# A change to a kernel

A Trainium2 kernel in Tile for eight cores. Each change is traced through the code before it is run; then its result is given, and at the end why.

## The inputs

From the reference program:

~~~python
D_MODEL = 1024
BATCH = 1
SEQ = 2048
DEPTH = 1
DEC_BATCH = 1
DEC_SEQ = 256
PAST_LEN = 128
DA_HEADS = 4
DA_HEAD_DIM = 64
DA_V_DIM = 2 * DA_HEAD_DIM
DA_WIDTH = DA_HEADS * DA_V_DIM
RW_WIDTH = D_MODEL - DA_WIDTH
RW_HEAD = 64
RW_HEADS = RW_WIDTH // RW_HEAD
DECAY_LORA = 64
ICLR_LORA = 64
GATE_LORA = 128
D_FF = 4 * D_MODEL
ROPE_THETA = 10000.0
Q_BLOCK = 128
NORM_EPS = 1e-6
LN_X_EPS = 64e-5
DA_QK_COLS = DA_HEADS * 2 * DA_HEAD_DIM
DA_COLS = 2 * DA_QK_COLS + DA_WIDTH
RW_COLS = 3 * RW_WIDTH + DECAY_LORA + ICLR_LORA + GATE_LORA
IN_COLS = DA_COLS + RW_COLS
kernel_name = "hymba_diffattn_birwkv7_encoder"
_first_inputs = setup_float32
_narrow_inputs = setup_float32
~~~

The reference program's inputs, by name, type and shape, before any split over the cores:

~~~text
x_prompt: bfloat16 [1, 2048, 1024]
x_sample: bfloat16 [1, 256, 1024]
norm1_g: bfloat16 [1, 1024]
w_in: bfloat16 [1, 1024, 3328]
q_norm_g: bfloat16 [1, 64]
k_norm_g: bfloat16 [1, 64]
lam_q1: bfloat16 [1, 64]
lam_k1: bfloat16 [1, 64]
lam_q2: bfloat16 [1, 64]
lam_k2: bfloat16 [1, 64]
subln_g: bfloat16 [1, 128]
mu_prev: bfloat16 [1, 1792]
mu_next: bfloat16 [1, 1792]
w0: bfloat16 [1, 2, 512]
w_up: bfloat16 [1, 2, 64, 512]
a0: bfloat16 [1, 2, 512]
a_up: bfloat16 [1, 2, 64, 512]
g_up: bfloat16 [1, 128, 512]
k_k: bfloat16 [1, 512]
k_a: bfloat16 [1, 512]
r_k: bfloat16 [1, 8, 64]
ln_x_g: bfloat16 [1, 512]
ln_x_b: bfloat16 [1, 512]
w_out: bfloat16 [1, 1024, 1024]
norm2_g: bfloat16 [1, 1024]
w_ff1: bfloat16 [1, 1024, 4096]
w_ff2: bfloat16 [1, 4096, 1024]
~~~

## The kernel

This version passes the check below. Parts that the changes do not touch are left out, as marked.

~~~python
import math
from contextlib import ExitStack
import numpy as np
import concourse.bass as bass
from concourse import mybir
from concourse.kernels.custom_comms.mesh import (
    tile_mesh_allgather_device,
    tile_mesh_alltoall_device,
)
F32 = mybir.dt.float32
BF = mybir.dt.bfloat16
FH = mybir.dt.float16
AF = mybir.ActivationFunctionType
OP = mybir.AluOpType
AX = mybir.AxisListType
GROUPS = [list(range(8))]
SHARD = ("core_a", "core_b", "hbm")
CDEC = math.exp(-0.5)
T = 2304
SEGS = [(0, 512), (512, 512), (1024, 512), (1536, 512), (2048, 256)]
def input_shard_spec():
    return {}
# ... lines 23 to 56 left out
def kernel(tc, ins, outs, dbg=None):
    nc = tc.nc
    pid = nc.sync.partition_id()
    es = ExitStack()
    es.enter_context(tc.block(schedule_with_timeline_sim=True))
    def dump(name, ap):
        if dbg is not None:
            dbg(nc, name, ap)
# ... lines 65 to 69 left out
    V = nc.vector
    A = nc.scalar
    G = nc.gpsimd
    PE = nc.tensor
    SY = nc.sync
    PEE = mybir.EngineType.PE
    E2 = (slice(0, 64), slice(64, 128))
    base = es.enter_context(tc.tile_pool(name="base", bufs=1))
    psum = es.enter_context(tc.tile_pool(name="psum", bufs=1, space=bass.MemoryType.PSUM))
    def ps(tag, dt=F32, n=512):
        nb = {"s": 3, "pv": 1, "ra": 2, "rb": 2}[tag]
        return psum.tile([128, n], dt, tag=tag, bufs=nb, name="ps_" + tag)
    early = tc.alloc_tile_pool(name="early", bufs=1, side="right")
    am = tc.alloc_tile_pool(name="am", bufs=1)
    mid = tc.alloc_tile_pool(name="mid", bufs=1)
    e0 = tc.alloc_tile_pool(name="e0", bufs=1)
    xp = e0.tile([128, 2, 1024], BF, name="xp")
    xs = e0.tile([38, 1024], BF, name="xs")
    x_pr = ins["x_prompt"][0]
    x_sm = ins["x_sample"][0]
    p128 = pid * 128
    p64 = pid * 64
    p32 = pid * 32
    SY.dma_start(out=xp[:, 0, :], in_=x_pr[bass.ds(p128, 128), :])
    g1b = e0.tile([128, 1024], BF, name="g1b")
    SY.dma_start(out=g1b[:], in_=ins["norm1_g"][0].partition_broadcast(128))
    SY.dma_start(out=xp[:, 1, :], in_=x_pr[bass.ds(p128 + 1024, 128), :])
    SY.dma_start(out=xs[0:32, :], in_=x_sm[bass.ds(p32, 32), :])
    cfh = base.tile([128, 256], FH, name="cfh")
    SY.dma_start(out=cfh[:], in_=cfh_d[:, :])
    for j, (src, off) in enumerate(
        (
            (x_pr, (p128 + 2047) % 2048),
            (x_pr, p128 + 1023),
            (x_sm, (p32 + 255) % 256),
            (x_pr, p128 + 128),
            (x_pr, (p128 + 1152) % 2048),
            (x_sm, (p32 + 32) % 256),
        )
    ):
        SY.dma_start(out=xs[32 + j : 33 + j, :], in_=src[bass.ds(off, 1), :])
    perm = cfh[:, 0:128]
    idh = cfh[:, 128:256]
    colb = base.tile([128, 16], BF, name="colb")
    colb2 = base.tile([128, 4], BF, name="colb2")
    V.memset(colb[:, 0:5], 0.0)
    hmk = base.tile([128, 6], F32, name="hmk")
    with nc.allow_non_contiguous_dma("columns"):
        SY.dma_start(out=hmk[:], in_=hm_d[bass.ds(pid, 1), :].partition_broadcast(128))
        for j, nm in ((1, "mu_prev"), (2, "mu_next")):
            src = ins[nm][0]
            SY.dma_start(out=colb2[:, j - 1 : j + 2 : 2], in_=src[1536:1792].rearrange("(j c) -> c j", j=2))
    w = ins["w_in"][0]
    def wload(name, parts, pool=None):
        n = sum(p[1] for p in parts)
        t_ = (pool or early).tile([128, 8, n], BF, name=name)
        o = 0
        for off, c in parts:
            SY.dma_start(out=t_[:, :, o : o + c], in_=w[:, bass.ds(off, c)].rearrange("(k p) c -> p k c", p=128))
            o += c
        return t_
    w_l = wload("w_l", [(3072, 256)], e0)
    w_rk = wload("w_rk", [(pid * 64 + 1536, 64), (pid * 64 + 2048, 64)])
    w_vv = wload("w_vv", [(pid * 64 + 2560, 64)])
    w_qk = wload("w_qk", [(pid * 64, 64), (pid * 64 + 512, 64)])
    cbf = base.tile([128, 128 + 128 + 64 + 640 + 512], BF, name="cbf")
    SY.dma_start(out=cbf[:], in_=cbf_d[:, :])
    rowt = base.tile([16, 128], BF, name="rowt")
    with nc.allow_non_contiguous_dma("rows"):
        for o_, nm in ((0, "mu_prev"), (3, "mu_next")):
            SY.dma_start(out=rowt[o_ : o_ + 3, 0:64], in_=ins[nm][0][0:1536].rearrange("(a c) -> a c", a=3)[:, bass.ds(p64, 64)])
        SY.dma_start(out=rowt[6:7, 0:64], in_=ins["q_norm_g"][:, :])
        SY.dma_start(out=rowt[7:8, 0:64], in_=ins["k_norm_g"][:, :])
        SY.dma_start(out=rowt[8:10, 0:64], in_=ins["w0"][0][:, bass.ds(p64, 64)])
        SY.dma_start(out=rowt[10:12, 0:64], in_=ins["a0"][0][:, bass.ds(p64, 64)])
        SY.dma_start(out=rowt[12:13, 0:64], in_=ins["k_k"][:, bass.ds(p64, 64)])
        SY.dma_start(out=rowt[13:14, 0:64], in_=ins["k_a"][:, bass.ds(p64, 64)])
        SY.dma_start(out=rowt[14:15, 0:64], in_=ins["r_k"][0][bass.ds(pid, 1), :])
    wup = base.tile([128, 2, 64], BF, name="wup")
    SY.dma_start(out=wup[0:64, :, :], in_=ins["w_up"][0][:, :, bass.ds(p64, 64)].rearrange("d r c -> r d c"))
    SY.dma_start(out=wup[64:128, :, :], in_=ins["a_up"][0][:, :, bass.ds(p64, 64)].rearrange("d r c -> r d c"))
    w_vd = wload("w_vd", [((pid // 2) * 128 + 1024, 128)])
    colf = base.tile([128, 32], F32, name="colf")
    V.memset(colf[:, 21:22], 1e-6)
# ... lines 154 to 168 left out
    rope = early.tile([128, 2, 2048], FH, name="rope")
    SY.dma_start(out=rope[:], in_=cs_d[:, :, :])
    gup = base.tile([128, 64], BF, name="gup")
    SY.dma_start(out=gup[:], in_=ins["g_up"][0][:, bass.ds(p64, 64)])
    lnb_ = base.tile([128, 2, 64], BF, name="lnb_")
    SY.dma_start(out=lnb_[:, 0, :], in_=ins["ln_x_g"][0][bass.ds(p64, 64)].partition_broadcast(128))
    SY.dma_start(out=lnb_[:, 1, :], in_=ins["ln_x_b"][0][bass.ds(p64, 64)].partition_broadcast(128))
    lamb = base.tile([128, 4, 64], BF, name="lamb")
    for j, nm in enumerate(("lam_q1", "lam_k1", "lam_q2", "lam_k2")):
        SY.dma_start(out=lamb[:, j, :], in_=ins[nm][0].partition_broadcast(128))
    def cf(j, r=slice(0, 128)):
        return colf[r, j : j + 1]
    A.preload_act_table_set("natural_log_exp_and_others")
    def rs_pow(out, in_, epsj, rows=slice(0, 128), tmp=None):
        tmp = out if tmp is None else tmp
        A.activation(out=tmp, in_=in_, func=AF.Ln, bias=cf(epsj, rows))
        A.activation(out=out, in_=tmp, func=AF.Exp, scale=-0.5)
    def sigm(out, in_):
        A.activation(out=in_, in_=in_, func=AF.Ln, bias=1.0)
        A.activation(out=out, in_=in_, func=AF.Exp, scale=-1.0)
    hTA = early.tile([128, 8, 8, 128], FH, name="hTA")
    hTB = early.tile([128, 8, 8, 128], FH, name="hTB")
    hTs = early.tile([128, 8, 256], FH, name="hTs")
    hmA = e0.tile([128, 8, 128], FH, name="hmA")
    hmB = e0.tile([128, 8, 128], FH, name="hmB")
    hmS = e0.tile([128, 8, 32], FH, name="hmS")
    hmC = e0.tile([128, 8, 6], FH, name="hmC")
    hb = e0.tile([128, 3, 1024], FH, name="hb")
    st = e0.tile([128, 8], F32, name="st")
    sqj = e0.tile([128, 1024], F32, name="sqj")
    def norm_tile(ti):
        n = 128 if ti < 2 else 38
        src = xp[:, ti, :] if ti < 2 else xs[:]
        A.activation(out=sqj[:n, :], in_=src, func=AF.Square, scale=1.0 / 32, accum_out=st[:n, ti : ti + 1])
        rs_pow(st[:n, 3 + ti : 4 + ti], st[:n, ti : ti + 1], 21, slice(0, n))
        V.scalar_tensor_tensor(out=hb[:n, ti, :], in0=src, scalar=st[:n, 3 + ti : 4 + ti], in1=g1b[:n, :], op0=OP.mult, op1=OP.mult)
        for q in range(2):
            pt = ps(("ra", "rb")[q], FH, 4 * n)
            for k in range(4):
                PE.transpose(pt[:, k * n : k * n + n], hb[:n, ti, (q * 4 + k) * 128 : (q * 4 + k + 1) * 128], idh[:n, :n])
            ks = slice(q * 4, q * 4 + 4)
            pv = pt[:].rearrange("p (k n) -> p k n", k=4)
            cp = V.tensor_copy if q == 0 else A.copy
            if ti == 0:
                cp(out=hmA[:, ks, :], in_=pv)
            elif ti == 1:
                cp(out=hmB[:, ks, :], in_=pv)
            else:
                cp(out=hmS[:, ks, :], in_=pv[:, :, 0:32])
                cp(out=hmC[:, ks, :], in_=pv[:, :, 32:38])
    norm_tile(0)
    tile_mesh_allgather_device(tc, hTA[:], hmA[:], "R p k f -> S p R k f", replica_groups=GROUPS)
    norm_tile(1)
    tile_mesh_allgather_device(tc, hTB[:], hmB[:], "R p k f -> S p R k f", replica_groups=GROUPS)
    norm_tile(2)
    V.tensor_copy(out=rowt[0:15, 64:128], in_=rowt[0:15, 0:64])
# ... lines 225 to 229 left out
    def mucoef(a, b):
        V.tensor_copy(out=colf[:, 1 + 2 * a : 1 + 2 * b], in_=colb2[:] if a == 2 else colb[:, 1:5])
        V.tensor_tensor(out=colf[:, 16 + a : 16 + b], in0=colf[:, 1 + 2 * a : 1 + 2 * b : 2], in1=colf[:, 2 + 2 * a : 2 + 2 * b : 2], op=OP.add)
        V.tensor_scalar(out=colf[:, 16 + a : 16 + b], in0=colf[:, 16 + a : 16 + b], scalar1=-1.0, scalar2=1.0, op0=OP.mult, op1=OP.add)
# ... lines 234 to 240 left out
    lg = mid.tile([128, 8, 2, 292], FH, name="lg")
    ml = e0.tile([128, 2, 292], FH, name="ml")
    zl = e0.tile([128, 2, 296], FH, name="zl")
    G.memset(zl[:], 0.0)
    for j in range(2):
# ... lines 246 to 259 left out
        le = e0.tile([128, 292], F32, tag="le", name="le")
# ... lines 261 to 264 left out
        else:
            A.activation(out=le[:], in_=m_, func=AF.Exp, scale=-1.0)
            sigm(m_, le[:])
    tile_mesh_allgather_device(tc, lg[:], ml[:], "R p j f -> S p R j f", replica_groups=GROUPS)
    tile_mesh_allgather_device(tc, hTs[:].rearrange("p k (r f) -> p k r f", r=8), hmS[:], "R p k f -> S p k R f", replica_groups=GROUPS)
    dm = mid.tile([128, 6, 128], FH, name="dm")
    V.memset(dm[:], 0.0)
# ... lines 272 to 277 left out
    dv = mid.tile([64, 3, 65], FH, name="dv")
    cm = mid.tile([64, 65], FH, name="cm")
# ... lines 280 to 285 left out
    Z = {}
    for nm, rows in (("rk", 128), ("v", 64)):
        Z[nm] = mid.tile([rows, 2312], FH, name="z_" + nm)
        for c in (0, 2050, 2308):
            G.memset(Z[nm][:, c : c + 2], 0.0)
    gss = mid.tile([128, 256], FH, name="gss")
    vt = mid.tile([128, 18, 64], BF, name="vt")
    qaug = am.tile([128, T], FH, name="qaug")
    kaug = am.tile([128, T], FH, name="kaug")
# ... lines 295 to 297 left out
    vda = am.tile([128, 18, 130], BF, name="vda")
    G.memset(vda[:, :, 128:129], 1.0)
    y0 = mid.tile([128, 18, 64], BF, name="y0")
    reff = mid.tile([128, T], BF, name="reff")
    pq_ = mid.tile([128, 36, 192], BF, name="pq_")
    V.memset(pq_[:, :, 0:128], 0.0)
    gS = mid.tile([128, 36], F32, name="gS")
    bon = mid.tile([128, 18], F32, name="bon")
    bonm = mid.tile([128, 18], F32, name="bonm")
    zal = mid.tile([128, 36, 64], BF, name="zal")
    zst = mid.tile([128, 36, 64], BF, name="zst")
    oa = [base.tile([128, 8, 192], BF, name="oa%d" % t) for t in range(2)]
    osm = base.tile([32, 8, 192], BF, name="osm")
    osw = base.tile([128, 2, 64], BF, name="osw")
    e0.release()
    el = tc.alloc_tile_pool(name="el", bufs=1)
    tr = tc.alloc_tile_pool(name="tr", bufs=1)
    def ow(b):
        return (0, b - 4) if 4 <= b < 12 else (1, b if b < 4 else b - 8)
    def as_seg(ap, i):
        return ap.rearrange("p (r f) -> p r f", r=4) if i < 4 else ap
    def seg_rhs(i, k):
        if i < 2:
            return hTA[:, 4 * i : 4 * i + 4, k, :]
        if i < 4:
            return hTB[:, 4 * i - 8 : 4 * i - 4, k, :]
        return hTs[:, k, :]
    def seg_l(i, rows):
        if i < 2:
            return lg[rows, 4 * i : 4 * i + 4, 0, 0:128]
        if i < 4:
            return lg[rows, 4 * i - 8 : 4 * i - 4, 0, 130:258]
        return lg[rows, :, 0, 260:292]
    def proj(wt, i, n, m, tag="s"):
        pt = ps(tag)
        for k in range(8):
            PE.matmul(as_seg(pt[:m, :n], i), wt[:, k, :], seg_rhs(i, k), start=(k == 0), stop=(k == 7))
        return pt
    def zoff(i):
        return 2 + SEGS[i][0] + (2 if i == 4 else 0)
    def inproj(i):
        s0, n = SEGS[i]
        for j, (nm, wt, m) in enumerate((("rk", w_rk, 128), ("v", w_vv, 64))):
            pt = proj(wt, i, n, m, ("ra", "rb")[j])
            A.copy(out=Z[nm][:, zoff(i) : zoff(i) + n], in_=pt[:m, :n])
    QB = 1
    def qkproj(i):
        s0, n = SEGS[i]
        pq = proj(w_qk, i, n, 128)
        sq = early.tile([128, 512], BF, tag="qsqk", name="qsqk", bufs=QB)
# ... lines 348 to 350 left out
        lnv = early.tile([128, 512], F32, tag="qyr", name="qyr", bufs=QB)
        rs_pow(lnv[:, :n], pss[:, :n], 21)
        xn = early.tile([128, 512], FH, tag="qxn", name="qxn", bufs=QB)
# ... lines 354 to 357 left out
        t1 = early.tile([128, 512], FH, tag="qkk", name="qkk", bufs=QB)
# ... lines 359 to 361 left out
        SY.dma_start(out=qaug[0:64, s0 : s0 + n], in_=t1[0:64, :n])
        SY.dma_start(out=kaug[0:64, s0 : s0 + n], in_=t1[64:128, :n])
# ... lines 364 to 377 left out
    def tt(nm, dt=FH, n=512, bufs=None):
        return el.tile([128, n], dt, tag=nm, name=nm, bufs=bufs)
    def elem(i):
# ... lines 381 to 383 left out
        N = slice(0, n)
# ... lines 385 to 439 left out
        ra = tr.tile([128, 2, n], BF, tag="RA%d" % i, name="RA")
        bt = tr.tile([128, n], BF, tag="Bt%d" % i, name="Bt")
        kt = tr.tile([128, n], BF, tag="Kt%d" % i, name="Kt")
# ... lines 443 to 461 left out
    def evac(out, in_):
        evac_n[0] += 1
        if evac_n[0] % 8 in (1, 4, 6):
            V.tensor_copy(out=out, in_=in_)
        else:
            A.copy(out=out, in_=in_)
    def rwbatch(groups):
# ... lines 469 to 471 left out
        def scores(g):
            ra, bt, kt = g["ra"], g["bt"], g["kt"]
            t_ = g["n"]
            g["RH"] = tr.tile([128, 2, 2, 128], BF, tag="RH%d" % t_, name="RH")
            g["TK"] = tr.tile([128, 2, 2, 2, 64], BF, tag="TK%d" % t_, name="TK")
            g["S"] = tr.tile([128, 2, 2, 192], BF, tag="S%d" % t_, name="Sb")
            g["X"] = [tr.tile([128, 2, 192], BF, tag="L%d1%d" % (t_, d), name="Xb") for d in range(2)]
# ... lines 479 to 493 left out
                    V.tensor_tensor(out=g["S"][:, bi, d, :], in0=sc[:, 0:192], in1=mask[d][:, 0:192], op=OP.mult)
# ... lines 495 to 507 left out
        def makv(g):
            bk = [ps("ra"), ps("rb")]
            for bi in range(2):
                for d in range(2):
                    for e in range(2):
                        er = E2[e]
                        PE.matmul(bk[e][er, (bi * 2 + d) * 64 : (bi * 2 + d) * 64 + 64], g["S"][er, bi, d, 128:192], vt[er, g["gb"] + bi, :], start=True, stop=True)
            for e in range(2):
                er = E2[e]
                evac(g["RH"][er, :, :, 64:128], bk[e][er, 0:256].rearrange("p (b d c) -> p b d c", b=2, d=2))
        def level(g, lv):
# ... lines 519 to 521 left out
            nx = [tr.tile([128, 2, 192], BF, tag="L%d%d%d" % (g["n"], lv % 2, p), name="Lv") for p in range(2)]
            with tc.manual_schedule(engines={PEE}):
                for bi in range(2):
                    for u in range(2):
                        for p in range(2):
                            d, e = (u, p) if lv % 2 == 0 else (p, u)
                            X, XT, TT_, XTT = cur[bi, d, e]
# ... lines 529 to 551 left out
        def tx(g):
            bk = [ps("ra"), ps("rb")]
            for bi in range(2):
                for d in range(2):
                    for e in range(2):
                        er = E2[e]
                        PE.matmul(bk[e][er, (bi * 2 + d) * 128 : (bi * 2 + d) * 128 + 128], g["cur"][bi, d, e], g["RH"][er, bi, d, :], start=True, stop=True)
            g["WU"] = tr.tile([128, 2, 2, 128], BF, tag="WU%d" % g["n"], name="WU")
            for e in range(2):
                er = E2[e]
                evac(g["WU"][er, :, :, :], bk[e][er, 0:512].rearrange("p (b d c) -> p b d c", b=2, d=2))
# ... lines 563 to 590 left out
                    dr = E2[d]
                    f0 = gb * 2 + e if d == 0 else lo + hi - 1 - ((gb + 1) * 2 + e)
                    dst = pq_[dr, f0 : f0 + 3 : 2, d * 64 : d * 64 + 64 + (128 - 64 * d)]
                    if d == 0:
                        dst = pq_[dr, f0 : f0 + 3 : 2, :].rearrange("p s (q c) -> p s q c", c=64)[:, :, 0:3:2, :]
                    else:
                        dst = pq_[dr, f0 : f0 + 3 : 2, 64:192].rearrange("p s (q c) -> p s q c", c=64)
                    evac(dst, bk[e][dr, 128:384].rearrange("p (q s c) -> p s q c", q=2, s=2))
                rr = ra[:, 0, gi * 256 : gi * 256 + 256].rearrange("p (b f) -> p b f", b=2)[:, :, e * 64 : e * 64 + 64]
                ro = reff[:, gb * 128 : gb * 128 + 256].rearrange("p (b f) -> p b f", b=2)[:, :, e * 64 : e * 64 + 64]
                V.tensor_tensor(out=ro, in0=bk[e][:, 0:128].rearrange("p (b f) -> p b f", b=2), in1=rr, op=OP.add)
                er = E2[e]
                evac(y0[er, gb : gb + 2, :], bk[e][er, 384:512].rearrange("p (b c) -> p b c", b=2))
        return [
            [lambda g=g: scores(g)] + [lambda g=g, lv=lv: level(g, lv) for lv in range(5)] + [lambda g=g: makv(g), lambda g=g: level(g, 5), lambda g=g: tx(g), lambda g=g: pqy(g)]
            for g in st_
        ]
    def chain(lo, hi, a, b):
        if a == lo:
            G.memset(zst[:, lo, :], 0.0)
        for s in range(a, b):
            pz = ps("ra")
            with tc.manual_schedule(engines={PEE}):
                PE.matmul(pz[:, 0:64], idb, pq_[:, s, 128:192], start=True, stop=False)
                PE.matmul(pz[:, 0:64], pq_[:, s, 0:128], zst[:, s, :], start=False, stop=True)
            V.tensor_scalar(out=zst[:, s + 1, :], in0=pz[:, 0:64], scalar1=gS[:, s : s + 1], scalar2=None, op0=OP.mult)
    def align(lo, hi, a, b):
        V.tensor_copy(out=zal[0:64, a:b, :], in_=zst[0:64, a:b, :])
        r0 = lo + hi - 1 - a
        r1 = lo + hi - 1 - b
        rev = slice(r0, None if r1 < 0 else r1, -1)
        A.copy(out=zal[64:128, a:b, :], in_=zst[64:128, rev, :])
    pre = {}
    def prep(b0, nb):
        pg = ps("ra")
        for b in range(nb):
            if b0 + b < 8:
                lh = lg[:, b0 + b, 1, 0:128]
            elif b0 < 16:
                lh = lg[:, b0 + b - 8, 1, 130:258]
            else:
                lh = gss[:, b * 128 : b * 128 + 128]
            PE.matmul(pg[:, b * 64 : b * 64 + 64], lh, gup[:], start=True, stop=True)
        bs = slice(b0, b0 + nb)
        def t3(tag, bufs=None):
            return el.tile([128, nb, 64], BF, tag=tag, name="pre_" + tag, bufs=bufs)
        pgs = t3("ea")
        A.copy(out=pgs[:], in_=pg[:, : nb * 64].rearrange("p (b c) -> p b c", c=64))
        vbg = t3("r2", 2)
        pgg = t3("k2", 2)
        G.tensor_tensor(out=vbg[:], in0=vt[:, bs, :], in1=bon[:, bs].unsqueeze(2).broadcast_to([128, nb, 64]), op=OP.mult)
        G.tensor_tensor(out=vbg[:], in0=vbg[:], in1=bonm[:, bs].unsqueeze(2).broadcast_to([128, nb, 64]), op=OP.add)
        G.tensor_tensor(out=vbg[:], in0=vbg[:], in1=lnb_[:, 1, :].unsqueeze(1).broadcast_to([128, nb, 64]), op=OP.add)
        G.tensor_tensor(out=vbg[:], in0=vbg[:], in1=pgs[:], op=OP.mult)
        G.tensor_tensor(out=pgg[:], in0=pgs[:], in1=lnb_[:, 0, :].unsqueeze(1).broadcast_to([128, nb, 64]), op=OP.mult)
        pre[b0] = (vbg, pgg)
    def post(b0, nb):
        vbg, pgg = pre[b0]
        pz = ps("rb")
        for b in range(nb):
            for e in range(2):
                c = (b0 + b) * 2 + e
                PE.matmul(pz[E2[e], b * 64 : b * 64 + 64], reff[:, c * 64 : c * 64 + 64], zal[:, c, :], start=True, stop=True)
        bs = slice(b0, b0 + nb)
        y = el.tile([128, nb, 64], F32, tag="sg", name="py")
        V.tensor_tensor(out=y[:], in0=pz[:, : nb * 64].rearrange("p (b c) -> p b c", c=64), in1=y0[:, bs, :], op=OP.add)
        s_ = el.tile([128, 32], F32, tag="a_", name="pst", bufs=2)
        y2 = el.tile([128, nb, 64], F32, tag="lc", name="py2")
        A.activation(out=y2[:], in_=y[:], func=AF.Square, scale=0.125)
        V.tensor_reduce(out=s_[:, 8 : 8 + nb], in_=y2[:], axis=AX.X, op=OP.add)
        V.tensor_tensor(out=y[:], in0=y[:], in1=pgg[:], op=OP.mult)
        rs_pow(s_[:, 16 : 16 + nb], s_[:, 8 : 8 + nb], 23)
        V.tensor_tensor(out=y[:], in0=y[:], in1=s_[:, 16 : 16 + nb].unsqueeze(2).broadcast_to([128, nb, 64]), op=OP.mult)
        oo = oa[ow(b0)[0]][:, ow(b0)[1] : ow(b0)[1] + nb, 128:192] if b0 < 16 else osw[:]
        V.tensor_tensor(out=oo, in0=y[:], in1=vbg[:], op=OP.add)
        if b0 == 16:
            for b in range(2):
                for s4 in range(4):
                    SY.dma_start(out=osm[:, b * 4 + s4, 128:192], in_=osw[s4 * 32 : s4 * 32 + 32, b, :])
    tl = {}
    def hp(f, *args):
        with tc.high_priority():
            return f(*args)
    inproj(0)
    inproj(1)
    qkproj(0)
    vproj(0)
    qkproj(1)
    vproj(1)
    inproj(2)
    inproj(3)
    tl[0] = hp(elem, 0)
    qkproj(2)
    vproj(2)
    tl[3] = hp(elem, 3)
    qkproj(3)
    vproj(3)
    inproj(4)
    G.tensor_copy(out=gss[:].rearrange("p (r f) -> p r f", r=8), in_=lg[:, :, 1, 260:292])
    qkproj(4)
    vproj(4)
    for i in (4, 1, 2):
        tl[i] = hp(elem, i)
    early.release()
    wo_p = tc.alloc_tile_pool(name="wo_p", bufs=1, side="right")
    w_o = wo_p.tile([128, 8, 1024], BF, name="w_o")
    SY.dma_start(out=w_o[:], in_=ins["w_out"][0].rearrange("(k p) c -> p k c", p=128))
    rp = [wo_p.tile([128, 8, 192], BF, name="rp%d" % t) for t in range(2)]
    rsm = wo_p.tile([32, 8, 192], BF, name="rsm")
    attp = tc.alloc_tile_pool(name="attp", bufs=1, side="right")
    def attn(q0, nq, k0, nk, kb0):
        nqb = nq // 128
        nkc = (nk + 511) // 512
        kc = min(nk, 512)
        nkt = nk // 128
        st = {}
        def p1(qb, c):
            if not st:
                st["mx"] = attp.tile([128, 4, 4], F32, tag="mx", name="mx", bufs=2)
            pt = ps("s")
            PE.matmul(pt[:, :kc], qaug[:, q0 + qb * 128 : q0 + qb * 128 + 128], kaug[:, k0 + c * 512 : k0 + c * 512 + kc], start=True, stop=True)
            V.tensor_reduce(out=st["mx"][:, qb, c : c + 1], in_=pt[:, :kc], axis=AX.X, op=OP.max)
        def p1e():
            nmh = attp.tile([128, 4], FH, tag="nmh", name="nmh", bufs=2)
            V.tensor_reduce(out=nmh[:, :nqb], in_=st["mx"][:, :nqb, :nkc], axis=AX.X, op=OP.max, negate=True)
            pm = ps("pv")
            for qb in range(nqb):
                PE.matmul(pm[64:65, qb * 128 : qb * 128 + 128], nmh[:, qb : qb + 1], idh, start=True, stop=True)
            A.copy(out=qaug[64:65, q0 : q0 + nq], in_=pm[64:65, :nq])
        def p2(k):
            if k == 0:
                st["P"] = attp.tile([128, 16, 512], BF, tag="P", name="P", bufs=2)
            pt = ps("s")
            PE.matmul(pt[:, :nq], kaug[:, k0 + k * 128 : k0 + k * 128 + 128], qaug[:, q0 : q0 + nq], start=True, stop=True)
            A.activation(out=st["P"][:, k, :nq], in_=pt[:, :nq], func=AF.Exp)
        ql = 128 if nk > 256 else 32
        def pv(qi):
            po = ps("pv")
            for k in range(nkt):
                PE.matmul(po[:ql, 0:129], st["P"][:, k, qi * ql : qi * ql + ql], vda[:, kb0 + k, 0:129], start=(k == 0), stop=(k == nkt - 1))
            rc = attp.tile([128, 1], F32, tag="rc", name="rc", bufs=4)
            V.reciprocal(out=rc[:ql, :], in_=po[:ql, 128:129])
            qb = q0 // 128 + qi
            oo = oa[ow(qb)[0]][:, ow(qb)[1], 0:128] if nk > 256 else osm[:, qi, 0:128]
            A.activation(out=oo, in_=po[:ql, 0:128], func=AF.Copy, scale=rc[:ql, :])
        return (
            [lambda qb=qb, c=c: p1(qb, c) for qb in range(nqb) for c in range(nkc)],
            p1e,
            [lambda k=k: p2(k) for k in range(nkt)],
            [lambda qi=qi: pv(qi) for qi in range(nq // ql)],
        )
    sa = attn(2048, 256, 2048, 256, 16)
    ga = [attn(g * 512, 512, 0, 2048, 0) for g in (1, 2, 0, 3)]
    def att_prog():
        for f in sa[0] + [sa[1]] + sa[2] + sa[3]:
            f()
        yield
        for j, f in enumerate(ga[0][0]):
            f()
            if j % 2 == 1:
                yield
        ga[0][1]()
        for g in range(4):
            for j in range(16):
                ga[g][2][j]()
                if g < 3:
                    ga[g + 1][0][j]()
                if g > 0 and j in (1, 3, 5, 7):
                    ga[g - 1][3][j // 2]()
                if j == 15 and g < 3:
                    ga[g + 1][1]()
                yield
        for f in ga[3][3]:
            f()
    ap_ = att_prog()
    def att(n):
        for _ in range(n):
            next(ap_, None)
    order = [(0, 0), (3, 1), (0, 1), (3, 0), (4, 0), (1, 0), (2, 1), (1, 1), (2, 0)]
    start = [0, 1, 3, 5, 10, 11, 13, 15, 20]
    after = {
        1: [(chain, 0, 32, 0, 4)],
        3: [(chain, 0, 32, 4, 8)],
        4: [(chain, 32, 36, 32, 35), (align, 32, 36, 32, 36), (prep, 16, 2), (post, 16, 2)],
        6: [(chain, 0, 32, 8, 12)],
        7: [(prep, 4, 4), (prep, 8, 4)],
        8: [(chain, 0, 32, 12, 24), (align, 0, 32, 8, 24), (post, 4, 4), (post, 8, 4), (prep, 0, 4), (prep, 12, 4), (chain, 0, 32, 24, 31), (align, 0, 32, 0, 8), (align, 0, 32, 24, 32)],
    }
    progs = {}
    for step in range(30):
        for gidx, (i, gi) in enumerate(order):
            k = step - start[gidx]
            if k < 0 or k >= 10:
                continue
            if k == 0:
                progs[gidx] = rwbatch([(gidx, i, gi, tl[i])])[0]
            hp(progs[gidx][k])
            if k == 9:
                for a_ in after.get(gidx, ()):
                    hp(*a_)
        if step >= 2:
            att(3)
    tr.release()
    with tc.high_priority():
        post(0, 4)
        post(12, 4)
    el.release()
    mid.release()
    tile_mesh_alltoall_device(tc, rsm[:], osm[:], "R p S c -> S p R c", replica_groups=GROUPS)
    tile_mesh_alltoall_device(tc, rp[0][:], oa[0][:], "R p S c -> S p R c", replica_groups=GROUPS)
    att(100)
    tile_mesh_alltoall_device(tc, rp[1][:], oa[1][:], "R p S c -> S p R c", replica_groups=GROUPS)
    wf = tc.alloc_tile_pool(name="wf", bufs=1)
    u2 = wf.tile([128, 32, 288], BF, name="u2")
    w1t = {c: wf.tile([128, 8, 1024], BF, name="w1_%d" % c) for c in (1, 2)}
    h2T = wf.tile([128, 8, 288], FH, name="h2T")
    x1 = wf.tile([128, 3, 1024], F32, name="x1")
    xr = wf.tile([128, 3, 1024], BF, name="xr")
    wfb = tc.alloc_tile_pool(name="wfb", bufs=1)
    w1t[0] = wfb.tile([128, 8, 1024], BF, name="w1_0")
    g2b = wfb.tile([128, 1024], BF, name="g2b")
    sub = wfb.tile([128, 128], BF, name="sub")
    sm = wfb.tile([128, 64], F32, name="sm")
    SY.dma_start(out=sub[:], in_=ins["subln_g"][0].partition_broadcast(128))
    SY.dma_start(out=g2b[:], in_=ins["norm2_g"][0].partition_broadcast(128))
    G.tensor_scalar(out=sub[:], in0=sub[:], scalar1=0.8, scalar2=None, op0=OP.mult)
    lamt = wfb.tile([128, 2, 64], F32, name="lamt")
    V.tensor_tensor(out=lamt[:, 0, :], in0=lamb[:, 0, :], in1=lamb[:, 1, :], op=OP.mult)
    V.tensor_tensor(out=lamt[:, 1, :], in0=lamb[:, 2, :], in1=lamb[:, 3, :], op=OP.mult)
    lams = wfb.tile([128, 4], F32, name="lams")
    V.tensor_reduce(out=lams[:, 0:2], in_=lamt[:], axis=AX.X, op=OP.add)
    A.activation(out=lams[:, 0:2], in_=lams[:, 0:2], func=AF.Exp)
    V.tensor_tensor(out=lams[:, 2:3], in0=lams[:, 1:2], in1=lams[:, 0:1], op=OP.subtract)
    V.tensor_scalar(out=lams[:, 2:3], in0=lams[:, 2:3], scalar1=0.2, scalar2=None, op0=OP.subtract)
    neglam = lams[:, 2:3]
    wch = []
    def wdma(o, i_):
        d = SY.dma_start(out=o, in_=i_)
        if len(wch) >= 2:
            tc.add_manual_dep(d.ins, wch[-2].ins.name, mybir.DependencyInfo(mybir.DependencyClass.Sync, mybir.DependencyReason.DATA), reason="weight stream")
        wch.append(d)
    attp.release()
    wr = tc.alloc_tile_pool(name="wr", bufs=1, side="right")
    w1t[3] = wr.tile([128, 8, 1024], BF, name="w1_3")
    def w1load(c):
        for q in range(2):
            wdma(w1t[c][:, :, q * 512 : q * 512 + 512], ins["w_ff1"][0][:, c * 1024 + q * 512 : c * 1024 + q * 512 + 512].rearrange("(k p) c -> p k c", p=128))
    w1load(0)
    SY.dma_start(out=xr[:, 0, :], in_=x_pr[bass.ds(p128 + 512, 128), :])
    SY.dma_start(out=xr[:, 1, :], in_=x_pr[bass.ds(p128 + (pid // 4) * 1024, 128), :])
    SY.dma_start(out=xr[0:32, 2, :], in_=x_sm[bass.ds(p32, 32), :])
    cpy = []
    TC = {0: 0, 1: 160, 2: 128}
    def front(ti, tp, tw):
        n = 128 if ti < 2 else 32
        tcs = slice(TC[ti], TC[ti] + n)
        def src(r):
            return rp[ti][:, r, 0:128] if ti < 2 else rsm[:, r, 0:128]
        od = wfb.tile([128, 4, 128], F32, tag="od%d" % (ti % 2), name="od")
        mx_ = wfb.tile([128, 1024], BF, tag="mxd%d" % (ti % 2), name="mxd")
        sv = rp[ti][:, :, 0:128] if ti < 2 else rsm[:, :, 0:128]
        V.scalar_tensor_tensor(out=od[:n], in0=sv[:, 1:8:2, :], scalar=neglam[:n], in1=sv[:, 0:8:2, :], op0=OP.mult, op1=OP.add)
        o_ = ti * 16
        for h in range(4):
            A.activation(out=mx_[:n, h * 128 : h * 128 + 128], in_=od[:n, h, :], func=AF.Square, scale=128**-0.5, accum_out=sm[:n, o_ + h : o_ + h + 1])
        rs_pow(sm[:n, o_ + 4 : o_ + 8], sm[:n, o_ : o_ + 4], 21, slice(0, n))
        for h in range(4):
            V.scalar_tensor_tensor(out=mx_[:n, h * 128 : h * 128 + 128], in0=od[:n, h, :], scalar=sm[:n, o_ + 4 + h : o_ + 5 + h], in1=sub[:n, :], op0=OP.mult, op1=OP.mult)
        rwsrc = rp[ti][:, :, 128:192] if ti < 2 else rsm[:, :, 128:192]
        cpy.append(G.tensor_copy(out=mx_[:n, 512:1024].rearrange("p (r c) -> p r c", r=8), in_=rwsrc))
        mt = wfb.tile([128, 8, 128], BF, tag="mt%d" % (ti % 2), name="mt")
        for q in range(2):
            pt = ps(tp, BF, 1024)
            for k in range(4):
                PE.transpose(pt[:, k * n : k * n + n], mx_[:n, (q * 4 + k) * 128 : (q * 4 + k + 1) * 128], idb[:n, :n])
            evac(mt[:, q * 4 : q * 4 + 4, 0:n], pt[:, : 4 * n].rearrange("p (k n) -> p k n", k=4))
        pos = [ps(tw), ps(tw)]
        for k4 in range(2):
            for hf in range(2):
                for k in range(4 * k4, 4 * k4 + 4):
                    PE.matmul(pos[hf][:n, :], mt[:, k, 0:n], w_o[:, k, hf * 512 : hf * 512 + 512], start=(k == 0), stop=(k == 7))
        for hf in range(2):
            po = pos[hf]
            V.tensor_tensor(out=x1[:n, ti, hf * 512 : hf * 512 + 512], in0=po[:n, :], in1=xr[:n, ti, hf * 512 : hf * 512 + 512], op=OP.add)
        h2 = wfb.tile([128, 1024], FH, tag="mxd%d" % (ti % 2), name="h2")
        A.activation(out=h2[:n, :], in_=x1[:n, ti, :], func=AF.Square, scale=1.0 / 32, accum_out=sm[:n, o_ + 12 : o_ + 13])
        rs_pow(sm[:n, o_ + 13 : o_ + 14], sm[:n, o_ + 12 : o_ + 13], 21, slice(0, n))
        V.scalar_tensor_tensor(out=h2[:n, :], in0=x1[:n, ti, :], scalar=sm[:n, o_ + 13 : o_ + 14], in1=g2b[:n, :], op0=OP.mult, op1=OP.mult)
        for q in range(2):
            pt = ps(tp, FH, 1024)
            for k in range(4):
                PE.transpose(pt[:, k * n : k * n + n], h2[:n, (q * 4 + k) * 128 : (q * 4 + k + 1) * 128], idh[:n, :n])
            evac(h2T[:, q * 4 : q * 4 + 4, tcs], pt[:, : 4 * n].rearrange("p (k n) -> p k n", k=4))
    def ff1(c0, n, nm):
        m = 0
        while m < 32:
            mm = min(nm, 32 - m)
            pu = ps("ra")
            for j in range(mm):
                mj = m + j
                for k in range(8):
                    PE.matmul(pu[:, j * n : j * n + n], w1t[mj // 8][:, k, (mj % 8) * 128 : (mj % 8) * 128 + 128], h2T[:, k, c0 : c0 + n], start=(k == 0), stop=(k == 7))
            pv = pu[:, 0 : mm * n].rearrange("p (j n) -> p j n", j=mm)
            ur = wfb.tile([128, 512], FH, tag="ur", name="ur")
            uv = ur[:, 0 : mm * n].rearrange("p (j n) -> p j n", j=mm)
            A.activation(out=uv, in_=pv, func=AF.Relu)
            V.tensor_tensor(out=u2[:, m : m + mm, c0 : c0 + n], in0=uv, in1=uv, op=OP.mult)
            m += mm
    hp(front, 0, "rb", "ra")
    wch[:] = [cpy[0], cpy[0]]
    for c in (1, 2, 3):
        w1load(c)
    hp(front, 2, "rb", "ra")
    ff1(0, 160, 3)
    w2src = ins["w_ff2"][0].rearrange("(k p) c -> p k c", p=128)
    w2 = [wr.tile([128, 32, 256], BF, name="w2_0")[:]]
    for c in range(3):
        w2.append(w1t[c][:].rearrange("p a b -> p (a b)").rearrange("p (k c) -> p k c", c=256))
    def w2load(c):
        for q in range(2):
            wdma(w2[c][:, q * 16 : q * 16 + 16, :], w2src[:, q * 16 : q * 16 + 16, c * 256 : (c + 1) * 256])
    w2load(0)
    hp(front, 1, "pv", "s")
    ff1(160, 128, 4)
    dump("x1", x1[:, 0:2, :])
    for c in (1, 2, 3):
        w2load(c)
    ogp = tc.alloc_tile_pool(name="ogp", bufs=1, side="right")
    ob = xr
    for pc in range(4):
        for mh in range(2):
            m = 2 * pc + mh
            pu = ps("s")
            for k in range(32):
                PE.matmul(pu[:, 0:288], w2[pc][:, k, mh * 128 : mh * 128 + 128], u2[:, k, :], start=(k == 0), stop=(k == 31))
            ft = wfb.tile([128, 288], BF, tag="ft", name="ft", bufs=2)
            A.copy(out=ft[:], in_=pu[:, 0:288])
            pt = ps("ra", BF, 1024)
            for ti in range(3):
                n = 128 if ti < 2 else 32
                PE.transpose(pt[:n, ti * 128 : ti * 128 + 128], ft[:, TC[ti] : TC[ti] + n], idb)
            ms = slice(m * 128, m * 128 + 128)
            V.tensor_tensor(out=ob[:, 0:2, ms], in0=pt[:, 0:256].rearrange("p (t c) -> p t c", t=2), in1=x1[:, 0:2, ms], op=OP.add)
            V.tensor_tensor(out=ob[0:32, 2, ms], in0=pt[0:32, 256:384], in1=x1[0:32, 2, ms], op=OP.add)
        pcs = slice(pc * 256, pc * 256 + 256)
        og = ogp.tile([128, 8, 2, 256], BF, tag="og", name="og", bufs=1)
        ogs = ogp.tile([32, 8, 256], BF, tag="ogs", name="ogs", bufs=1)
        tile_mesh_allgather_device(tc, ogs[:], ob[0:32, 2, pcs], "R p f -> S p R f", replica_groups=GROUPS)
        tile_mesh_allgather_device(tc, og[:], ob[:, 0:2, pcs], "R p t f -> S p R t f", replica_groups=GROUPS)
        SY.dma_start(out=outs[1][0][:, pcs].rearrange("(r p) d -> p r d", p=32), in_=ogs[:])
        SY.dma_start(out=outs[0][0][512:1536, pcs].rearrange("(r p) d -> p r d", p=128), in_=og[:, :, 0, :])
        for t in range(2):
            SY.dma_start(out=outs[0][0][t * 1536 : t * 1536 + 512, pcs].rearrange("(r p) d -> p r d", p=128), in_=og[:, t * 4 : t * 4 + 4, 1, :])
    ogp.release()
    wr.release()
    wo_p.release()
    wfb.release()
    wf.release()
    am.release()
    es.close()
~~~

## The check

Each version is built for the chip and then run in the instruction-level simulator with its race detector on. The run must end, and the outputs must be finite and agree with the reference within bounds. A version can fail by a data race, a semaphore race, a deadlock, NaN or inf, wrong values, a read of memory that it has not written, or a refusal by the build. The simulator fills memory that was never written with NaN and refuses most reads of bytes that still belong to an earlier tile. Tile gives a tile its slot at its first write; tiles of one tag take their slots in the order in which the code first writes them, while other ready work may be reordered; a deadlock over slots is found when the kernel is built.

## Change 1, to the kernel above

~~~diff
--- before.py
+++ after.py
@@ -788,6 +788,8 @@
             if k == 9:
                 for a_ in after.get(gidx, ()):
                     hp(*a_)
+                if gidx == 4:
+                    tile_mesh_alltoall_device(tc, rsm[:], osm[:], "R p S c -> S p R c", replica_groups=GROUPS)
         if step >= 2:
             att(3)
     tr.release()
@@ -796,21 +798,22 @@
         post(12, 4)
     el.release()
     mid.release()
-    tile_mesh_alltoall_device(tc, rsm[:], osm[:], "R p S c -> S p R c", replica_groups=GROUPS)
     tile_mesh_alltoall_device(tc, rp[0][:], oa[0][:], "R p S c -> S p R c", replica_groups=GROUPS)
     att(100)
     tile_mesh_alltoall_device(tc, rp[1][:], oa[1][:], "R p S c -> S p R c", replica_groups=GROUPS)
     wf = tc.alloc_tile_pool(name="wf", bufs=1)
     u2 = wf.tile([128, 32, 288], BF, name="u2")
-    w1t = {c: wf.tile([128, 8, 1024], BF, name="w1_%d" % c) for c in (1, 2)}
-    h2T = wf.tile([128, 8, 288], FH, name="h2T")
-    x1 = wf.tile([128, 3, 1024], F32, name="x1")
-    xr = wf.tile([128, 3, 1024], BF, name="xr")
+    w1t = {c: wf.tile([128, 8, 1024], BF, name="w1_%d" % c) for c in range(3)}
     wfb = tc.alloc_tile_pool(name="wfb", bufs=1)
-    w1t[0] = wfb.tile([128, 8, 1024], BF, name="w1_0")
+    h2T = wfb.tile([128, 8, 288], FH, name="h2T")
+    x1 = wfb.tile([128, 3, 1024], F32, name="x1")
+    xr = wfb.tile([128, 3, 1024], BF, name="xr")
     g2b = wfb.tile([128, 1024], BF, name="g2b")
     sub = wfb.tile([128, 128], BF, name="sub")
     sm = wfb.tile([128, 64], F32, name="sm")
+    SY.dma_start(out=xr[:, 0, :], in_=x_pr[bass.ds(p128 + 512, 128), :])
+    SY.dma_start(out=xr[:, 1, :], in_=x_pr[bass.ds(p128 + (pid // 4) * 1024, 128), :])
+    SY.dma_start(out=xr[0:32, 2, :], in_=x_sm[bass.ds(p32, 32), :])
     SY.dma_start(out=sub[:], in_=ins["subln_g"][0].partition_broadcast(128))
     SY.dma_start(out=g2b[:], in_=ins["norm2_g"][0].partition_broadcast(128))
     G.tensor_scalar(out=sub[:], in0=sub[:], scalar1=0.8, scalar2=None, op0=OP.mult)
@@ -833,12 +836,8 @@
     wr = tc.alloc_tile_pool(name="wr", bufs=1, side="right")
     w1t[3] = wr.tile([128, 8, 1024], BF, name="w1_3")
     def w1load(c):
-        for q in range(2):
-            wdma(w1t[c][:, :, q * 512 : q * 512 + 512], ins["w_ff1"][0][:, c * 1024 + q * 512 : c * 1024 + q * 512 + 512].rearrange("(k p) c -> p k c", p=128))
-    w1load(0)
-    SY.dma_start(out=xr[:, 0, :], in_=x_pr[bass.ds(p128 + 512, 128), :])
-    SY.dma_start(out=xr[:, 1, :], in_=x_pr[bass.ds(p128 + (pid // 4) * 1024, 128), :])
-    SY.dma_start(out=xr[0:32, 2, :], in_=x_sm[bass.ds(p32, 32), :])
+        for q in range(4):
+            wdma(w1t[c][:, :, q * 256 : q * 256 + 256], ins["w_ff1"][0][:, c * 1024 + q * 256 : c * 1024 + q * 256 + 256].rearrange("(k p) c -> p k c", p=128))
     cpy = []
     TC = {0: 0, 1: 160, 2: 128}
     def front(ti, tp, tw):
@@ -846,8 +845,8 @@
         tcs = slice(TC[ti], TC[ti] + n)
         def src(r):
             return rp[ti][:, r, 0:128] if ti < 2 else rsm[:, r, 0:128]
-        od = wfb.tile([128, 4, 128], F32, tag="od%d" % (ti % 2), name="od")
-        mx_ = wfb.tile([128, 1024], BF, tag="mxd%d" % (ti % 2), name="mxd")
+        od = wfb.tile([128, 4, 128], F32, tag="od%d" % ti, name="od")
+        mx_ = wfb.tile([128, 1024], BF, tag="mxd%d" % ti, name="mxd")
         sv = rp[ti][:, :, 0:128] if ti < 2 else rsm[:, :, 0:128]
         V.scalar_tensor_tensor(out=od[:n], in0=sv[:, 1:8:2, :], scalar=neglam[:n], in1=sv[:, 0:8:2, :], op0=OP.mult, op1=OP.add)
         o_ = ti * 16
@@ -858,7 +857,7 @@
             V.scalar_tensor_tensor(out=mx_[:n, h * 128 : h * 128 + 128], in0=od[:n, h, :], scalar=sm[:n, o_ + 4 + h : o_ + 5 + h], in1=sub[:n, :], op0=OP.mult, op1=OP.mult)
         rwsrc = rp[ti][:, :, 128:192] if ti < 2 else rsm[:, :, 128:192]
         cpy.append(G.tensor_copy(out=mx_[:n, 512:1024].rearrange("p (r c) -> p r c", r=8), in_=rwsrc))
-        mt = wfb.tile([128, 8, 128], BF, tag="mt%d" % (ti % 2), name="mt")
+        mt = wfb.tile([128, 8, 128], BF, tag="mt%d" % ti, name="mt")
         for q in range(2):
             pt = ps(tp, BF, 1024)
             for k in range(4):
@@ -872,7 +871,7 @@
         for hf in range(2):
             po = pos[hf]
             V.tensor_tensor(out=x1[:n, ti, hf * 512 : hf * 512 + 512], in0=po[:n, :], in1=xr[:n, ti, hf * 512 : hf * 512 + 512], op=OP.add)
-        h2 = wfb.tile([128, 1024], FH, tag="mxd%d" % (ti % 2), name="h2")
+        h2 = wfb.tile([128, 1024], FH, tag="mxd%d" % ti, name="h2")
         A.activation(out=h2[:n, :], in_=x1[:n, ti, :], func=AF.Square, scale=1.0 / 32, accum_out=sm[:n, o_ + 12 : o_ + 13])
         rs_pow(sm[:n, o_ + 13 : o_ + 14], sm[:n, o_ + 12 : o_ + 13], 21, slice(0, n))
         V.scalar_tensor_tensor(out=h2[:n, :], in0=x1[:n, ti, :], scalar=sm[:n, o_ + 13 : o_ + 14], in1=g2b[:n, :], op0=OP.mult, op1=OP.mult)
@@ -898,7 +897,7 @@
             m += mm
     hp(front, 0, "rb", "ra")
     wch[:] = [cpy[0], cpy[0]]
-    for c in (1, 2, 3):
+    for c in range(4):
         w1load(c)
     hp(front, 2, "rb", "ra")
     ff1(0, 160, 3)
~~~

### Trace

1. Hunks in diff order.
 a. The `rsm`/`osm` all-to-all moves into the step loop, after the `after` list of `gidx == 4`. It touches `rsm` (wo_p) and `osm` (base).
 b. The old call after `mid.release()` goes.
 c. `w1_0` moves from `wfb` to `wf`; `h2T`, `x1`, `xr` move from `wf` to `wfb`; the three `xr` loads move up to just after `sm`.
 d. `w1load` becomes four quarter loads of 256 columns; the call `w1load(0)` before the front goes.
 e. In `front`, tags `od`, `mxd`, `mt` go from `ti % 2` to `ti`, so two slots of each become three.
 f. `h2` takes tag `mxd%d" % ti`.
 g. The loop after `hp(front, 0, ...)` runs over `range(4)`.

2. Hunk a: is `osm` fully written before the moved call? `gidx` 4 is `(4, 0)` with `start[4]` = 10, so k == 9 falls at step 19. The attention half is `osm[:, qi, 0:128]` from `sa[3]`. With nq = 256 and ql = 32 that is qi 0 to 7, all traced in the first piece of `att_prog` before its first `yield`, at step 2. The RWKV half is `osm[:, b * 4 + s4, 128:192]` in `post(16, 2)`, the last entry of `after[4]`; b 0..1 and s4 0..3 give slots 0 to 7. Both halves precede the call in code, and Tile tracks each as a read after write on the `osm` tile. The inserted lines come after the `for a_` loop, so the suspicion closes there.

3. Does anything write `osm` after step 19 or `rsm` early? `att` at later steps runs `ga`, whose nk is 2048, so `pv` picks `oa`. `post` with b0 below 16 picks `oa` too. `rsm` is allocated in `wo_p` before the loop, and its only reader is `front(2)`. So nothing writes `osm` after step 19, and `rsm` has no second writer.

4. Does every core issue its collectives in one order? Every core runs the same unrolled program: rsm, rp[0], rp[1], in that order as before. The body of the collective helper is not printed; nothing in the call's operands changed, only the place.

5. Hunk c: `xr` is written by three DMAs: `xr[:, 0, :]`, `xr[:, 1, :]` and `xr[0:32, 2, :]`. The reader is `in1=xr[:n, ti, ...]` with n = 32 for ti 2, so only written rows are read there. Later `ob = xr` is overwritten per column piece and read as `ob[:, 0:2, pcs]` and `ob[0:32, 2, pcs]`. The same rows hold, and the names precede their uses.

6. Hunk d: with q 0..3 the columns are 0:256, 256:512, 512:768 and 768:1024, source offset c*1024 + q*256. The middle case c = 2, q = 1 is source 2304:2560 into 256:512. The last, c = 3, q = 3, is 3840:4096. All 4096 columns are covered. `ff1` reads `w1t[mj // 8]` after the loop over `range(4)` has written all four tiles, in code order.

7. The dependency chain: `wch[:] = [cpy[0], cpy[0]]` needs `cpy` non-empty, and `front(0)` appended it. The first and second loads each have len 2 or 3 and depend on `wch[-2]`, both resolving to `cpy[0]`; the third load depends on the first. `cpy[0]` is the GpSimd copy of `front(0)`, which needs `rp[0]` and not a weight. Does `front(0)` need `w1t`? It ends at `h2T`, so there is no cycle. `w2load` later uses `w1t[0..2]` as storage after `ff1` reads them; the tracked write-after-read covers that.

8. Hunks e and f: within one `front`, `h2` reuses the slot of `mx_` with the last read of `mx_` being the first four-plus-four transposes, traced before. `h2` is FH and `mx_` BF, 2048 bytes each. No overlap arises between ti values now. The cost is space: one more slot each of `od` (4*128*4 = 2048), `mxd` (2048), `mt` (8*128*2 = 2048), so +6144 bytes. Hunk c only moves bytes between two pools that live together.

9. Is there room for 6144 bytes? The tightest place is after `ogp` is opened: `base`, `am`, `wf`, `wfb` stand on the left, and `wo_p`, `wr`, `ogp` on the right. `wfb` is released after `ogp`.
 - base, printed tiles with 32-byte padding: cfh 512, colb 32, colb2 32, hmk 32, cbf 2944, rowt 256, wup 256, colf 128, gup 128, lnb_ 256, lamb 512, oa 6144, osm 3072, osw 256. Sum 14560.
 - am: qaug 4608, kaug 4608, vda 4680 padded to 4704. Sum 13920.
 - wf: u2 18432, w1t three times 16384 = 49152. Sum 67584.
 - wfb: h2T 4608, x1 12288, xr 6144, g2b 2048, sub 256, sm 256, lamt 512, lams 32, od 6144, mxd 6144, mt 6144, ur 1024, ft 2*576 = 1152. Sum 46752.
 - left total: 14560 + 13920 + 67584 + 46752 = 142816.
 - wo_p: w_o 16384, rp 6144, rsm 3072 = 25600.
 - wr: w1_3 16384, w2_0 16384 = 32768.
 - ogp: og 8*2*256*2 = 8192, ogs 8*256*2 = 4096, together 12288.
 - right total: 70656.
 Grand total 213472 bytes per partition.

10. The SBUF page of the Trainium skill gives 224 KiB active less 16 KiB of descriptor scratch, about 208 KiB usable, that is 212992 bytes. The total exceeds it by 480 bytes.

11. Cross-check on the passing code: the same sum less 6144 is 207328, which fits with 5664 bytes to spare, so the limit is consistent with the earlier version. Is the overrun only padding? Unpadded, colb2 saves 24, hmk 8, lams 16 and vda 24, 72 in all, leaving 408 over. Tiles of fewer partitions (`osm`, `rsm`, `ogs`, `rowt`) still take their bytes on every partition. Omitted lines could only add tiles to these pools, not remove any.

12. Could the dead `od`, `mxd` and `mt` slots be lent to `ogp`? They belong to `wfb`, which the code holds until `wfb.release()` after `ogp.release()`. The two pools therefore coexist with their whole extents.

13. The total just after `wfb` is opened is lower: with `attp` in place of `wr` and `ogp`, the right side is 25600 plus `P` 32768 plus small tiles, under 60 KiB, against 142816 on the left.

14. Weighing: the moved collective, the quarter loads and the moved tiles are ordered by the lines quoted. The one fault is the extra slots of three tags, which push the sum of simultaneously open pools to 213472 against 212992. It holds on every schedule and is met when the pools are placed. The forecast is that the build refuses the kernel for lack of SBUF space when `ogp` must fit beside `wfb`. The remaining doubt is the exact usable limit, since the margin is 480 bytes.

Verdict before the run: the build refuses it (chance of passing: 14 in 100).

### Result

The version was refused by the build.

~~~text
ValueError: Not enough space for pool "ogp" with 12 kb per partition, max_allocated=0 in MemoryType.SB. There was 11.375 kb per partition left
Pool allocated at kernel.py:917
~~~

## Trying a fix

Steps 8 to 11 found it: three slots for each of `od`, `mxd` and `mt` overfill the space. The message asks 12 kb for `ogp`, 12288 bytes, and has 11.375 kb, 11648, so 640 are missing against the 480 computed. Giving `mt` only its used `n` columns returns 1536.

~~~diff
--- before.py
+++ after.py
@@ -858,5 +858,5 @@
         rwsrc = rp[ti][:, :, 128:192] if ti < 2 else rsm[:, :, 128:192]
         cpy.append(G.tensor_copy(out=mx_[:n, 512:1024].rearrange("p (r c) -> p r c", r=8), in_=rwsrc))
-        mt = wfb.tile([128, 8, 128], BF, tag="mt%d" % ti, name="mt")
+        mt = wfb.tile([128, 8, n], BF, tag="mt%d" % ti, name="mt")
         for q in range(2):
             pt = ps(tp, BF, 1024)
~~~

For `ti` 2, `mt` shrinks from 2048 to 512 bytes per partition, so 11648 + 1536 = 13184 bytes are left, 896 more than `ogp` asks. Every use of `mt` stops at `0:n`, and for the other two values `n` is 128 as before. All three slots stay separate. The refusal may have hidden a second fault: the moved all-to-all is the main doubt, since its helper is not printed. The traced dependencies of the loads and copies hold, so passing is more likely than not. Chance of passing: 77 in 100.

The patched version passed the check.

The run confirms that returning 1536 bytes lets the pools fit and that the rest of the change passes with it. It does not test the moved all-to-all or the quarter loads alone, and the patched version was not run on a chip. The patch cures the fault: three slots of each tag stay and no part of the change is given up. `od` and `mxd` offer no like saving, as their unused part is partitions.

## Why change 1 failed

The rule is the builder's, and its message reports the breach: pools open together must fit the bytes of a partition. A tile also takes its bytes on every partition however few it uses, which the message does not say. Before the change `ti % 2` let `ti` 2 share the slots of `ti` 0, so `wf` and `wfb` together were 6144 bytes smaller and the same `ogp` fitted with 5504 bytes to spare.

On a chip. The build refuses this version, so no program exists and nothing reaches a chip.

The trace in hindsight. The forecast was right. Steps 8 and 9 decided it and hold: three extra slots of 2048 bytes, and the sum at the opening of `ogp`.

The shortfall is 160 bytes larger than the 480 computed, so that much more is taken or withheld somewhere the printed lines do not show. The doubt in step 14 about the exact limit is settled in the direction forecast. The moved all-to-all and the quarter loads, traced in steps 2 to 7, stay in the patched version, which passed.

To carry over. When a change gives a tile tag more distinct names, multiply the new slots by their bytes and add the product to the sum of all pools open together at the tightest moment while the tag's pool is open, here when `ogp` is opened beside `wfb`.
